# A change to a kernel

A Trainium2 kernel in raw Bass. Each change is traced through the code before it is run; then its result is given, and at the end why.

## The inputs

From the reference program:

~~~python
D_MODEL = 1024
BATCH = 1
SEQ = 512
DEPTH = 1
POOL_WINDOWS = (2, 4, 8, 16)
POOL_GROUPS = len(POOL_WINDOWS)
POOL_GROUP_W = 128
POOL_W = POOL_GROUPS * POOL_GROUP_W
N_HEADS = 8
HEAD_DIM = 64
N_KV_GROUPS = 2
HEADS_PER_GROUP = N_HEADS // N_KV_GROUPS
ATTN_W = N_HEADS * HEAD_DIM
KV_W = N_KV_GROUPS * HEAD_DIM
N_KV_SLOTS = 6
N_NSA_BRANCHES = 3
CMP_BLOCK = 32
CMP_STRIDE = 16
CMP_HIDDEN = 128
SEL_BLOCK = 64
N_SELECT = 16
WINDOW = 512
QUERY_CHUNK = 16
ROPE_THETA = 500000.0
ROT_DIM = HEAD_DIM // 4
N_MERGE = 2
D_FF = 2816
CONV_WIDTH = 3
IN_W = POOL_W + ATTN_W + N_KV_SLOTS * KV_W + N_HEADS * N_NSA_BRANCHES + N_MERGE * D_MODEL
RMS_EPS = 1e-6
NEG_INF = -1e30
SEL_FORCE = 1e9
DEPTH_2 = 2
CHUNK = 64
Q_BLOCK = 128
EPS = 1e-6
GLA_HEADS = 4
GLA_DK = 64
GLA_DV = 128
GLA_RANK = 16
GLA_TAU = 16.0
DSA_HEADS = 4
DSA_HD = 128
IDX_HEADS = 8
IDX_HD = 64
TOPK_MAX = 256
DIFF_HEADS = 4
DIFF_HD = 64
BR_W = 512
N_BRANCH = 3
N_IN = int(sum(SIZES))
F32 = jnp.float32
def setup_inputs(seed=0):
    out = dict(first_inputs(seed))
    for name, value in second_inputs(seed + 1).items():
        if name != "x":
            out[name + "_2"] = value
    return out
def setup_inputs(seed=0):
    import zlib
    import numpy as np
    out = dict(_drawn_inputs(seed))
    spreads = {}
    factors = {'q_norm_g': 8.0,
     'k_norm_g': 8.0,
     'conv_b': 8.0,
     'norm_g_2': 2.858,
     'gla_ba_2': 2.958,
     'gla_norm_g_2': 7.579,
     'dsa_qn_g_2': 8.0,
     'dsa_kn_g_2': 8.0,
     'diff_qn_g_2': 8.0,
     'diff_kn_g_2': 8.0,
     'diff_lq1_2': 3.294,
     'diff_lk1_2': 8.0,
     'diff_lk2_2': 8.0}
    for name, (base, spread) in spreads.items():
        noise = np.random.default_rng([zlib.crc32(name.encode()), seed]).standard_normal(out[name].shape)
        drawn = base * np.exp(spread * noise) if base else spread * noise
        out[name] = jnp.asarray(drawn.astype(out[name].dtype))
    for name, factor in factors.items():
        out[name] = (out[name] * factor).astype(out[name].dtype)
    return out
~~~

## The kernel

This version passes the check below. Parts that the changes do not touch are left out, as marked.

~~~python
from contextlib import ExitStack
import numpy as np
import concourse.bass as bass
from concourse import mybir
F32 = mybir.dt.float32
F32R = mybir.dt.float32r
BF16 = mybir.dt.bfloat16
I32 = mybir.dt.int32
ALU = mybir.AluOpType
ACT = mybir.ActivationFunctionType
AX = mybir.AxisListType
P = 128
S = 512
D = 1024
KT = D // P
# ... lines 16 to 36 left out
V_QG, V_KG = 124, 125
# ... lines 38 to 72 left out
IN_FOUR = [(i, half) for half in range(2) for i in range(QT)]
IN_TWO = [(2 * pair + i, half) for pair in range(2) for half in range(2) for i in range(2)]
# ... lines 75 to 83 left out
def two_block_kernel(nc, x_in, pos_in, w_in, vec_in, cst_in, msk_in, cmpw_in, small_in, out):
    with ExitStack() as ctx:
        def sb(name, shape, dt):
            return ctx.enter_context(nc.sbuf_tensor(name, shape, dt))
        def sem(name):
            return ctx.enter_context(nc.semaphore(name))
        xT = sb("xT", [P, KT, S], F32)
        hhi, hlo = sb("hhi", [P, KT, S], F32R), sb("hlo", [P, KT, S], F32R)
# ... lines 92 to 99 left out
        pp = [ctx.enter_context(nc.psum_tensor(f"pp{i}", [P, S], F32)) for i in range(2)]
        ps = [ctx.enter_context(nc.psum_tensor(f"ps{i}", [P, S], F32)) for i in range(2)]
        pt = [ctx.enter_context(nc.psum_tensor(f"pt{i}", [P, S], F32)) for i in range(2)]
# ... lines 103 to 123 left out
        ident, ones, suf = (con(c, P) for c in (C_ID, C_ONE, C_SUF))
        idb = msk[:, M_ID:M_ID + P]
        raw_in = [sem(f"raw_in{i}") for i in range(2)]
        w_hi, w_lo = sem("w_hi"), sem("w_lo")
        mm_done, a_free = sem("mm_done"), sem("a_free")
        evac = sem("evac")
        const_in = sem("const_in")
# ... lines 131 to 136 stand in the diff
        sq_ready, sq_acc, ss_done, root_ready = sem("sq_ready"), sem("sq_acc"), sem("ss_done"), sem("root_ready")
        inv_ready, inv_spread, t_ready = sem("inv_ready"), sem("inv_spread"), sem("t_ready")
        h_free, nrm_hi, nrm_lo = sem("h_free"), sem("nrm_hi"), sem("nrm_lo")
        ik_scaled, vn_in = sem("ik_scaled"), sem("vn_in")
        post = sem("post")
        rope_red, rope_sin = sem("rope_red"), sem("rope_sin")
        cmp_in, blk_ready, hid_done, hid_out = sem("cmp_in"), sem("blk_ready"), sem("hid_done"), sem("hid_out")
# ... lines 144 to 150 left out
        part_hi = sem("part_hi")
# ... lines 152 to 155 left out
        x_ready = sem("x_ready")
        y_ready, y_lo, m_lo = sem("y_ready"), sem("y_lo"), sem("m_lo")
# ... lines 158 to 193 left out
        def dve_conv(dve, c, slot):
            dve.wait_ge(w_hi, c + 1)
            nc.vector.tensor_tensor(wlo[:, slot, :], wraw[:, slot, :], whi[:, slot, :].bitcast(F32),
                                    ALU.subtract).then_inc(w_lo, 1)
# ... lines 198 to 215 left out
        def pe_tile(pe, t, par, product):
            if not (isinstance(t, int) and t < 2):
                pe.wait_ge(evac, t - 1)
            product(pp[par]).then_inc(mm_done, 1)
        def pe_fm(pe, name, l, h, kt, cols, ready=None, late=None, only=None, first=0):
            c0, n, t0, per = section(name, l)
            par0, slot0 = par_of(name, l)
            def body(j):
                for k in range(min(2, n)):
# ... lines 225 to 228 left out
                    if late is not None:
                        t = t0 + (2 * j + k) * per
                        for part in late:
                            for m in range(per):
                                if part is late[0]:
                                    pe.wait_ge(evac, t + m - 1)
# ... lines 235 to 245 left out
                                if part is late[1]:
                                    last.then_inc(mm_done, 1)
# ... lines 248 to 281 left out
        def pe_tile_part(pe, name, l, n, part, parts):
            c0, _, t0, per = section(name, l)
            par0, slot0 = par_of(name, l)
            k, m = n // per, n % per
            if part == 0:
                pe.wait_ge(w_hi, c0 + k + 1)
                pe.wait_ge(evac, t0 + n - 1)
            wh, wl = weights((slot0 + k) % 2, KT, 256)
            size = KT // parts
            cc = slice(m * P, m * P + P)
            last = high_first(pe, c0 + k, pp[(par0 + n) % 2][:, :], [
                ((wh[:, x, cc], wl[:, x, cc]), (hhi[:, x, :], hlo[:, x, :]), lambda: None)
                for x in range(part * size, part * size + size)], False, part == 0, part == parts - 1)
            if part == parts - 1:
                last.then_inc(mm_done, 1)
        def par_of(name, l):
            c, _, t, _ = section(name, l)
            return t % 2, c % 2
        def act_tiles(act, name, l, evacuate, only=None):
            c0, n, t0, per = section(name, l)
            par0, slot0 = par_of(name, l)
            def body(j):
                for k in range(min(2, n)):
                    for m in range(per):
                        t = t0 + (2 * j + k) * per + m
                        act.wait_ge(mm_done, t + 1)
                        evacuate(pp[(par0 + k * per + m) % 2], (2 * j + k) * per + m, m).then_inc(evac, 1)
# ... lines 309 to 313 left out
        def is_last(name, l):
            return name == "wout2" and l == LAYERS - 1
# ... lines 316 to 318 left out
        def dve_next(dve, name, l, after=None):
            c0, n, t0, per = section(name, l)
            _, slot0 = par_of(name, l)
# ... lines 322 to 332 left out
            if n == 0:
                return wv(2048 + 512 * k, S)
            return wv(norm_at(n, 2), S) if k == 0 else wv(norm_at(n, k % 2), S)
        def gain(n, k):
            return col((V_MIX, V_FFN, V_N2, V_N2 + 8)[n] + k)
        def normed(n, k):
            return wv(8192 + 512 * k, S) if n == 1 else xT[:, k, :]
# ... lines 340 to 353 stand in the diff
                                           in1=hhi[:, k, :].bitcast(F32), op0=ALU.mult,
                                           op1=ALU.subtract).then_inc(xg_lo, 1)
        def pool_squares(pool, n):
            acc = squares(n, 0)
            for k in range(1, KT):
                pool.wait_ge(sq_ready, KT * n + k + 1)
                pool.drain()
                nc.gpsimd.tensor_tensor(acc, acc, squares(n, k), ALU.add).then_inc(sq_acc, 1)
        def pe_raw(pe, n, name, l, j, step, width=P):
            c0, _, t0, per = section(name, l)
            par0, slot0 = par_of(name, l)
# ... lines 365 to 367 left out
            if t0 + j >= 4:
                pe.wait_ge(evac, t0 + j - 1)
            wh, wl = weights((slot0 + k) % 2, KT, 256)
            cc = slice(m * P, m * P + width)
            if m == 0:
                last = high_first(pe, c0 + k, pp[(par0 + j) % 2][0:width, :], [
                    ((wh[:, x, cc], wl[:, x, cc]), (hhi[:, x, :], hlo[:, x, :]),
                     lambda x=x: pe.wait_ge(xg_lo, KT * n + x + 1) if step == 0 else None)
                    for x in range(KT)], False, True, True)
            for x in range(KT if m > 0 else 0):
                last = three(pp[(par0 + j) % 2][0:width, :], (wh[:, x, cc], wl[:, x, cc]), (hhi[:, x, :], hlo[:, x, :]),
# ... lines 379 to 381 left out
            last.then_inc(mm_done, 1)
# ... lines 383 to 399 left out
        def act_root(act, n):
            act.wait_ge(ss_done, n + 1)
            nc.scalar.activation(stat[:, 40:44], ps[0][:, 0:QT], ACT.Sqrt, scale=1.0 / D,
                                 bias=con(C_EPS)).then_inc(root_ready, 1)
        def act_swap(act, n, k):
            if k < KT - 1:
                act.wait_ge(h_free, 7 * n + k + 1)
            else:
                act.wait_ge(mm_done, swap_tile(n) + 1)
            act.wait_ge(t_ready, KT * n + k + 1)
            nc.scalar.activation(hhi[:, k, :], normed(n, k), ACT.Copy).then_inc(nrm_hi, 1)
# ... lines 411 to 428 left out
        def dve_swap(dve, n):
            for k in range(KT):
                dve.wait_ge(nrm_hi, KT * n + k + 1)
                nc.vector.tensor_tensor(hlo[:, k, :], normed(n, k), hhi[:, k, :].bitcast(F32),
                                        ALU.subtract).then_inc(nrm_lo, 1)
# ... lines 434 to 463 left out
        mg_f = [wv(4096 + 512 * j, S) for j in range(6)] + [wv(7424 + 512 * j, S) for j in range(2)]
# ... lines 465 to 475 left out
        mr = [rv(0, 2 * KT * S).rearrange("p (x y s) -> p y x s", y=2, s=S)[:, y, :, :] for y in range(2)]
        mw = [rv(1024, 2 * KT * S).rearrange("p (x y s) -> p y x s", y=2, s=S)[:, y, :, :] for y in range(2)]
        yn = [rv(1024, 4, S), rv(3072, 4, S)]
        MW_X = (4, 5, 6, 7, 0, 1, 2, 3)
# ... lines 480 to 511 left out
        def pe_scores(pe, u, i, q, k, rows, mask):
# ... lines 513 to 515 left out
            bank = ps[i % 2]
            three(bank[:, 0:w], [x[rows, i * P:i * P + P] for x in q], [x[rows, 0:w] for x in k], True, False)
            at, mk = mask(i)
            nc.tensor.matmul(bank[:, at:w], idb, mk, start=False, stop=True).then_inc(sc_ready, 1)
# ... lines 520 to 589 left out
        def dve_pt_pair(dve, s, kb):
            w = S - P * kb
            for g in range(2):
                dve.wait_ge(pt_hi, 8 * s + 2 * kb + g + 1)
                nc.vector.tensor_tensor(pt_r[g][1][:, KOFF[kb]:KOFF[kb] + w], pt[g][:, 0:w],
                                        pt_r[g][0][:, KOFF[kb]:KOFF[kb] + w].bitcast(F32),
                                        ALU.subtract).then_inc(pt_lo, 1)
# ... lines 597 to 622 left out
        def dve_pt(dve, v, kb):
            w = S - P * kb
            dve.wait_ge(pt_hi, 4 * v + kb + 1)
            nc.vector.tensor_tensor(pt_r[v % 2][1][:, KOFF[kb]:KOFF[kb] + w], pt[kb % 2][:, 0:w],
                                    pt_r[v % 2][0][:, KOFF[kb]:KOFF[kb] + w].bitcast(F32),
                                    ALU.subtract).then_inc(pt_lo, 1)
# ... lines 629 to 635 left out
        def split_pool(pool, parts, src):
            nc.gpsimd.tensor_copy(parts[0], src)
            pool.drain()
            return nc.gpsimd.tensor_tensor(parts[1], src, parts[0].bitcast(F32), ALU.subtract)
        def copy_to(dst, func=ACT.Copy, **kw):
            return lambda bank, n, m: nc.scalar.activation(tile(dst, n), bank[:, :], func, **kw)
        def tile(v, n):
            return v[:, n, :] if isinstance(n, int) else v[:, bass.ds(n, 1), :].rearrange("p a s -> p (a s)")
        def gated_add(dve, t0, first, gate, branch, n, par, merged_tile):
            dve.wait_ge(evac, t0 + n + 1)
            if first:
                nc.vector.tensor_tensor(merged_tile, gate, branch[:, par, :], ALU.mult).then_inc(post, 1)
            else:
                nc.vector.tensor_tensor(branch[:, par, :], gate, branch[:, par, :], ALU.mult)
                dve.drain()
                nc.vector.tensor_tensor(merged_tile, merged_tile, branch[:, par, :], ALU.add).then_inc(post, 1)
        def act_branch(act, name, l, post0, branch, also=None):
            c0, n, t0, per = section(name, l)
            par0, slot0 = par_of(name, l)
            for k in range(n):
                for m in range(4):
                    tt = 4 * k + m
                    act.wait_ge(mm_done, t0 + tt + 1)
                    if tt >= 2:
                        act.wait_ge(post, post0 + tt - 1)
                    nc.scalar.activation(branch[:, m % 2, :], pp[(par0 + m) % 2][:, :], ACT.Copy).then_inc(evac, 1)
# ... lines 662 to 664 left out
        def pe_branch(pe, name, l, operand, ready):
            c0, n, t0, per = section(name, l)
            par0, slot0 = par_of(name, l)
            for k in range(n):
# ... lines 669 to 671 left out
                for m in range(4):
                    def product(bank):
                        if m == 0:
                            return high_first(pe, c0 + k, bank[:, :], [
                                ((wh[:, x, 0:P], wl[:, x, 0:P]), (y[0][:, x, :], y[1][:, x, :]), lambda x=x: ready(k, x))
                                for x in range(4)], False, True, True)
                        for x in range(4):
                            cc = slice(m * P, m * P + P)
                            last = three(bank[:, :], (wh[:, x, cc], wl[:, x, cc]), (y[0][:, x, :], y[1][:, x, :]),
                                         x == 0, x == 3)
                        return last
                    pe_tile(pe, t0 + 4 * k + m, (par0 + m) % 2, product)
        def act_out(act, name, l, dst, norm):
# ... lines 685 to 706 stand in the diff
            nc.vector.tensor_tensor(tile(xT, n), tile(xT, n), tile(src, n), ALU.add).then_inc(x_ready, 1)
        def y_rows(g):
            return slice(64 * g, 64 * g + 64)
        U1 = 16
        PAIRS = 8
        FF = [0, 8, 16]
        FF_ORDER = [([], []), ([], []), ([0], []), ([1], []), ([2], [3]), ([4], [5]), ([6], []), ([7], [])]
# ... lines 714 to 717 left out
        def pe_tm_tile(pe, name, l, n, first=0, end=KT, ready=None):
            c0, _, t0, _ = section(name, l)
            par0, slot0 = par_of(name, l)
# ... lines 721 to 723 left out
            pe.wait_ge(evac, t0 + n - 1)
            wh, wl = weights((slot0 + k) % 2, KT, 256)
            tt = slice(i * P, i * P + P)
            for x in range(first, end):
                if ready is not None:
                    ready(x)
                last = three(pp[(par0 + n) % 2][:, 0:256], (hhi[:, x, tt], hlo[:, x, tt]), (wh[:, x, :], wl[:, x, :]),
                             x == 0, x == KT - 1)
            if end == KT:
                last.then_inc(mm_done, 1)
        def act_tm_tile(act, name, l, n, dst, func=ACT.Copy, convert=True):
            c0, _, t0, _ = section(name, l)
            par0, slot0 = par_of(name, l)
            act.wait_ge(mm_done, t0 + n + 1)
            src = pp[(par0 + n) % 2][:, 0:256]
            if len(dst.shape) == 3:
                src = src.rearrange("p (h d) -> p h d", h=2)
            nc.scalar.activation(dst, src, func).then_inc(evac, 1)
            if n % QT == QT - 1 and convert:
                act_next(act, name, l, c0 + n // QT, (slot0 + n // QT) % 2)
        def wide_bank(name, l, i):
            par0, _ = par_of(name, l)
            return po[i] if name in FOUR_BANKS and i < 2 else pp[(par0 + i) % 2]
        def pe_wide(pe, name, l, p, first=0, end=4, ready=None):
            c0, _, t0, _ = section(name, l)
            _, slot0 = par_of(name, l)
            four = name in FOUR_BANKS
            i, half = (IN_FOUR if four else IN_TWO)[p]
            if first == 0:
                if i == 0:
                    pe.wait_ge(w_hi, c0 + half + 1)
                if half == 0:
                    pe.wait_ge(evac, t0 + i - (3 if four else 1))
            wh, wl = weights((slot0 + half) % 2, 4, 512)
# ... lines 758 to 762 left out
            if end == 4 and half == 1:
                last.then_inc(mm_done, 1)
            if end == 4 and half == 0 and i == QT - 1:
                last.then_inc(a_free, 1)
        def act_wide(act, name, l, i, dst, func=ACT.Copy):
            act.wait_ge(mm_done, section(name, l)[2] + i + 1)
            src = wide_bank(name, l, i)[:, :]
            if len(dst.shape) == 3:
                src = src.rearrange("p (h d) -> p h d", h=4)
            nc.scalar.activation(dst, src, func).then_inc(evac, 1)
        def act_after_first(act, name, l):
            act.wait_ge(a_free, 1 if l is None else 2 + len(WIDE) * l + WIDE.index(name))
# ... lines 775 to 790 left out
        def act_t(act, n, dst, bank, gain):
            act.wait_ge(t_done, n + 1)
            nc.scalar.activation(dst, bank[:, :], ACT.Copy, scale=gain).then_inc(t_hi, 1)
        def dve_t(dve, n, parts, bank, gain):
            dve.wait_ge(t_hi, n + 1)
            nc.vector.scalar_tensor_tensor(out=parts[1], in0=bank[:, :], scalar=gain, in1=parts[0].bitcast(F32),
                                           op0=ALU.mult, op1=ALU.subtract).then_inc(t_lo, 1)
# ... lines 798 to 828 left out
        def act_relu(act, l, p):
            i, e = 1 + p // 4, 24 * l + 2 * p
            for g in range(2):
# ... lines 832 to 834 left out
                nc.scalar.activation(relu_f[(e + g) % 4][:, 0:P * (i + 1)], ps[g][:, 0:P * (i + 1)], ACT.Relu,
                                     scale=inv8[:, i:i + 1]).then_inc(ix_relu, 1)
        def dve_accumulate(dve, l, p):
            i, e = 1 + p // 4, 24 * l + 2 * p
            w, sc = P * (i + 1), sc_f[1 + p // 4]
            for g in range(2):
# ... lines 841 to 845 left out
                else:
                    dve.drain()
                    nc.vector.scalar_tensor_tensor(out=sc, in0=r, scalar=iw_f[:, i, hd:hd + 1], in1=sc,
                                                   op0=ALU.mult, op1=ALU.add).then_inc(ix_acc, 1)
# ... lines 850 to 926 left out
        D_BANKS = (po[0], po[1], ps[0], ps[1])
        def pe_layer(pe, l):
# ... lines 929 to 931 left out
            for p in range(12):
                pe_wide(pe, "bq" if p < 8 else "bk", l, p % 8, ready=h_ready(pe, 2 + l) if p in (0, 4) else None)
                if p == 1:
                    pe.wait_ge(evac, section("ikg", l)[2] + 1)
# ... lines 936 to 1039 left out
            pe_fm(pe, "gq", l, h, KT, 256)
# ... lines 1041 to 1052 left out
            for c in range(8 + 1):
# ... lines 1054 to 1067 left out
                if c >= 1:
# ... lines 1069 to 1072 left out
                    for hd in range(4):
                        rows, at = y_rows(hd % 2), P * (hd // 2)
                        bank = D_BANKS[2 * ((c - 1) % 2) + hd % 2]
                        last = nc.tensor.matmul(bank[:, at:at + P], gq_f[rows, hd // 2, P * i:P * i + P],
                                                st_f[(c - 1) % 2][rows, hd // 2, :],
                                                start=True, stop=True)
                    last.then_inc(gla_o, 1)
            pe_fm(pe, "agate", l, h, KT, 256, only=0)
            pe.wait_ge(y_scaled, 8 * l + 8)
            for x in range(4):
# ... lines 1083 to 1089 stand in the diff
        def act_layer(act, l):
            n0 = 2 + l
            c0, _, t0, _ = section("ikg", l)
            par0, slot0 = par_of("ikg", l)
            act.wait_ge(mm_done, t0 + 1)
            for half in range(2):
                nc.scalar.activation(ik_f[y_rows(half), :], pp[par0][0:64, :], ACT.Copy)
            nc.scalar.activation(alr_f[64:72, :], pp[par0][64:72, :], ACT.Copy)
            nc.scalar.activation(alr_f[0:16, :], pp[par0][96:112, :], ACT.Copy)
            act.drain().then_inc(evac, 1)
            act_root(act, n0)
            act_next(act, "ikg", l, c0, slot0)
            c0, _, t0, _ = section("iq", l)
            par0, slot0 = par_of("iq", l)
            def query_high(n):
                act.wait_ge(mm_done, t0 + n + 1)
                nc.scalar.activation(iqr[0][:, n, :], pp[(par0 + n) % 2][:, :], ACT.Copy).then_inc(part_hi, 1)
# ... lines 1107 to 1110 left out
            nc.scalar.activation(ikr[0], ik_f, ACT.Copy).then_inc(part_hi, 1)
# ... lines 1112 to 1125 left out
            for x in range(4):
                nc.scalar.activation(xT[:, 4 + x, :], q_tm_l[:, x, :], ACT.Square).then_inc(ln_sq, 1)
# ... lines 1128 to 1131 left out
            for x in range(4):
                nc.scalar.activation(xT[:, x, :], k_tm_l[:, x, :], ACT.Square).then_inc(ln_sq, 1)
# ... lines 1134 to 1138 left out
            nc.scalar.activation(ln_root[:, 0:32], ln_ss[:, 0:32], ACT.Sqrt, scale=1.0 / P,
# ... lines 1140 to 1142 left out
            c0, _, t0, _ = section("bz", l)
            par0, slot0 = par_of("bz", l)
            for n in range(4):
# ... lines 1146 to 1148 left out
                act.wait_ge(mm_done, t0 + n + 1)
                nc.scalar.activation(z_b[:, n, :], pp[(par0 + n) % 2][:, :], ACT.Silu).then_inc(evac, 1)
                if n % 2 == 1:
                    act_next(act, "bz", l, c0 + n // 2, (slot0 + n // 2) % 2)
            for s in range(4 + 1):
                for i in range(QT):
# ... lines 1155 to 1167 left out
                    t, half = IN_TWO[p]
# ... lines 1169 to 1189 left out
            nc.scalar.activation(ln_root, ln_ss, ACT.Sqrt, scale=1.0 / 64, bias=con(C_EPS)).then_inc(ln_rt, 1)
# ... lines 1191 to 1198 left out
            c0, _, t0, _ = section("cgate", l)
            par0, slot0 = par_of("cgate", l)
            for s in range(4 + 1):
                for i in range(QT):
# ... lines 1203 to 1216 left out
                    if s < 4 and i % 2 == 1:
                        m = 2 * s + i // 2
                        act.wait_ge(mm_done, t0 + m + 1)
                        nc.scalar.activation(gate_c[m], pp[(par0 + m) % 2][:, :], ACT.Copy).then_inc(evac, 1)
# ... lines 1221 to 1254 left out
            for c in range(8 + 1):
                t, half = IN_TWO[c] if c < 8 else (0, 0)
# ... lines 1257 to 1261 left out
                if c >= 1:
                    i, rows = (c - 1) // 2, y_rows((c - 1) % 2)
                    act.wait_ge(gla_o, 8 * l + c)
                    for g in range(2):
                        bank = D_BANKS[2 * ((c - 1) % 2) + g]
                        dst = a_f[rows, i, :].rearrange("p (h g d) -> p h g d", h=2, g=2)[:, :, g, :]
# ... lines 1268 to 1290 left out
                act_tiles(act, "wout2", l, copy_to(prod_f))
# ... lines 1292 to 1310 left out
        def dve_branch(dve, name, l, b, also=None):
            c0, n, t0, per = section(name, l)
            _, slot0 = par_of(name, l)
# ... lines 1314 to 1321 left out
        def dve_layer(dve, l):
            p0 = PART1 + PART_LAYER * l
            _, _, t0, _ = section("iq", l)
            par0, _ = par_of("iq", l)
# ... lines 1326 to 1524 left out
        def pool_layer(pool, l):
# ... lines 1526 to 1532 left out
            def low_part(c):
                pool.wait_ge(w_hi, c + 1)
                nc.gpsimd.tensor_tensor(wlo[:, c % 2, :], wraw[:, c % 2, :], whi[:, c % 2, :].bitcast(F32),
                                        ALU.subtract).then_inc(w_lo, 1)
            c0 = section("bq", l)[0]
            pool.wait_ge(w_lo, c0 + 1)
            for k in range(-1, 12):
                low_part(c0 + k + 2)
                if k == 6:
                    pool.wait_ge(evac, section("bgate", l)[2])
# ... lines 1543 to 1549 left out
            pool.wait_ge(evac, section("bbr", l)[2])
# ... lines 1551 to 1567 left out
            pool.wait_ge(evac, section("agate", l)[2])
            for i in range(QT):
                nc.gpsimd.tensor_tensor(a_f[:, i, :], a_f[:, i, :], z_a[:, i, :], ALU.mult).then_inc(o_gated, 1)
            for x in range(KT):
                pool.wait_ge(part_hi, p0 + 9 + x + 1)
                nc.gpsimd.tensor_tensor(mr[1][:, x, :], merged[:, x, :], mr[0][:, x, :].bitcast(F32),
                                        ALU.subtract).then_inc(m_lo, 1)
# ... lines 1575 to 1579 left out
        def act_ff(act, r, k):
            n = sum(ROUNDS[:r]) + k
            act.wait_ge(ff_prod, n + 1)
            nc.scalar.activation(mr[0][:, k, :], gp_f[:, k, :], ACT.Copy).then_inc(ff_hi, 1)
        @block.tensor
        def _(pe):
# ... lines 1586 to 1590 left out
            for x in range(KT):
# ... lines 1592 to 1595 left out
                pe.wait_ge(xg_lo, x + 1)
                for m in range(2):
                    cc = slice(m * P, m * P + P)
                    last = three(po[m][:, :], (wh[:, x, cc], wl[:, x, cc]), (hhi[:, x, :], hlo[:, x, :]), x == 0, x == KT - 1)
                    if x == KT - 1:
                        last.then_inc(mm_done, 1)
# ... lines 1602 to 1631 left out
            for t in range(4):
                bank = (pt[0], pt[1], ps[0], ps[1])[t]
# ... lines 1634 to 1658 left out
            for i in range(QT):
                bank = pt[i // 2][:, 256 * (i % 2):256 * (i % 2) + 256]
                for t in range(4):
                    nc.tensor.matmul(bank.rearrange("p (g t n) -> p g t n", g=2, t=4)[:, :, t, :],
                                     q_f[:, t, i * P:i * P + P], kcd, start=(t + i % 2 == 0), stop=False)
                seen = msk[:, M_CMP + 32 * i:M_CMP + 32 * i + 32].unsqueeze(1).broadcast_to([P, 8, 32])
                last = nc.tensor.matmul(bank, idb, seen, start=False, stop=(i % 2 == 1))
# ... lines 1666 to 1668 left out
            pe.wait_ge(evac, t0 + 1)
# ... lines 1670 to 1698 left out
                if s == 0:
                    pe.wait_ge(cs_p, 1)
                    for g in range(2):
                        for i in range(QT):
                            last = nc.tensor.transpose(pt[g][:, i * P:i * P + P], cp_f[:, i, g, :], ident)
                        last.then_inc(ct_done, 1)
            pe_pv_pair(pe, PAIRS - 1, 3)
# ... lines 1706 to 1712 stand in the diff
            for r in range(3):
                pe_fm(pe, f"up{r}", None, h, KT, 256, h_ready(pe, 1) if r == 0 else None, first=(r == 0))
                pe_fm(pe, f"down{r}", None, mr, ROUNDS[r], 256,
                      lambda x: pe.wait_ge(ff_lo, FF[r] + x + 1), late=(range(ROUNDS[r] - 1), [ROUNDS[r] - 1]))
            for l in range(LAYERS):
                pe_layer(pe, l)
        @block.scalar
        def _(act):
            act.wait_ge(warm, 1)
            nc.scalar.activation(stat[:, 61:62], stat[:, 60:61], ACT.Copy)
            def first_high(c, half):
                act.wait_ge((w_begun if half == 0 else raw_in)[c], 16)
                cols = slice(1024 * half, 1024 * half + 1024)
                nc.scalar.activation(whi[:, c, cols], wraw[:, c, cols], ACT.Copy).then_inc(w_first, 1)
                if half == 1:
# ... lines 1728 to 1730 left out
            for k in range(KT):
                act.wait_ge(x_in_sem[k // 2], 16)
                nc.scalar.activation(hhi[:, k, :], xT[:, k, :], ACT.Copy, scale=gain(0, k)).then_inc(xg_hi, 1)
# ... lines 1734 to 1737 left out
            for k in (0, 4, 1, 5, 2, 6, 3, 7):
                nc.scalar.activation(squares(0, k), xT[:, k, :], ACT.Square).then_inc(sq_ready, 1)
# ... lines 1740 to 1742 left out
            c0, _, t0, _ = section("u")
            par0, slot0 = par_of("u", None)
            for n in range(4):
                act.wait_ge(mm_done, t0 + n + 1)
                nc.scalar.activation(u_f[:, n, :], (po[0], po[1], pp[0], pp[1])[n][:, :], ACT.Copy).then_inc(evac, 1)
# ... lines 1748 to 1752 left out
            c0, _, t0, _ = section("cmp")
            par0, slot0 = par_of("cmp", None)
            for n in range(2):
# ... lines 1756 to 1758 left out
                act.wait_ge(mm_done, t0 + n + 1)
                nc.scalar.activation(kcv_f[:, n, :], pp[(par0 + n) % 2][:, :], ACT.Copy).then_inc(evac, 1)
# ... lines 1761 to 1798 left out
            c0, _, t0, _ = section("vsw")
            par0, slot0 = par_of("vsw", None)
            for n in range(4):
                act_tm_tile(act, "vsw", None, n, v_f[:, n, :])
                if n == 1:
                    for t in range(4):
                        act.wait_ge(tq_done, t + 1)
                        nc.scalar.activation(q_f[:, t, :], (pt[0], pt[1], ps[0], ps[1])[t][:, :], ACT.Copy,
                                             scale=col(V_QG)).then_inc(q_out, 1)
            for b in range(2):
                act.wait_ge(tk_done, b + 1)
                nc.scalar.activation(kr[b][0], po[b][:, :], ACT.Copy, scale=col(V_KG + 1 + b)).then_inc(tk_hi, 1)
            act.wait_ge(small_done, 1)
            for g in range(2):
                last = nc.scalar.activation(kcd[y_rows(g), 32 * g:32 * g + N_CMP], pt[0][y_rows(g), 0:N_CMP], ACT.Copy,
                                            scale=col(V_KG)[y_rows(g), :])
# ... lines 1815 to 1827 left out
            for s in range(PAIRS + 1):
                for i in range(QT):
# ... lines 1830 to 1835 left out
                    if s < PAIRS and i % 2 == 1:
                        m = 2 * s + i // 2
                        act.wait_ge(mm_done, t0 + m + 1)
                        nc.scalar.activation(mg_f[m], pp[(par0 + m) % 2][:, :], ACT.Copy).then_inc(evac, 1)
# ... lines 1840 to 1854 left out
            for x in range(4):
                nc.scalar.activation(yn[0][:, x, :], q_f[:, x, :], ACT.Copy).then_inc(part_hi, 1)
# ... lines 1857 to 1859 left out
            def merge_high(x):
                act.wait_ge(post, (12 if x < 4 else 8) + x % 4 + 1)
                nc.scalar.activation(mw[0][:, x, :], mg_f[x], ACT.Copy).then_inc(part_hi, 1)
            for k in range(n):
                for m in range(4):
                    tt = 4 * k + m
                    act.wait_ge(mm_done, t0 + tt + 1)
                    if tt >= 2:
                        act.wait_ge(post, tt - 1)
                    nc.scalar.activation(br_f[:, m % 2, :], pp[(par0 + m) % 2][:, :], ACT.Copy).then_inc(evac, 1)
# ... lines 1870 to 1913 left out
        def dve_cmp_scale(dve, cp):
# ... lines 1915 to 1926 left out
            for x in range(2):
                part = cp[:, 16 * x:16 * x + 16, :]
# ... lines 1929 to 1961 left out
        def dve_window(dve, g, w):
            src = u_f[:, g, :]
            cur, span, bufs = src, 1, [xT[:, 6, :], xT[:, 7, :]]
            while span < w:
                dst = bufs[0] if cur is not bufs[0] else bufs[1]
# ... lines 1967 to 1977 left out
        def _(dve):
# ... lines 1979 to 1988 left out
            def first_low(c, half):
                dve.wait_ge(w_first, 2 * c + half + 1)
# ... lines 1991 to 2035 left out
            dve.wait_ge(evac, section("cmp")[2] + 2)
            nc.vector.tensor_tensor(kcv_f, kcv_f, ps[1][:, :].unsqueeze(1).broadcast_to([P, 2, S]), ALU.mult)
            dve.drain()
            for kv in range(2):
                for odd in range(2):
                    for g in range(2):
                        src = kcv_f[y_rows(g), kv, :]
# ... lines 2043 to 2048 left out
            for x in range(4):
                lo_g, hi_g = col(V_ROPE + ROT * x, 8), col(V_ROPE + ROT * x + 8, 8)
                for y, (table, gain) in enumerate(((cos_t, lo_g), (sin_t, hi_g), (cos_t, hi_g), (sin_t, lo_g))):
                    if x == 0 or x >= 2:
                        dst = rope_t[(0, 3, 1, 2)[x]][y]
                    else:
                        dst = rope_t[3][y]
# ... lines 2056 to 2069 left out
            for i in range(QT):
                dve.wait_ge(tm_squared, i + 1)
                nc.vector.tensor_reduce(hss[:, 8 * i:8 * i + 8], tm_sq[i % 2].rearrange("p (h d) -> p h d", d=64), AX.X,
                                        ALU.add).then_inc(tm_summed, 1)
# ... lines 2074 to 2083 left out
            for x in range(2):
                dve.wait_ge(tm_squared, 5 + x)
                nc.vector.tensor_reduce(hss[:, 32 + 8 * x:40 + 8 * x], tm_sq[x].rearrange("p (h d) -> p h d", d=64), AX.X,
                                        ALU.add).then_inc(tm_summed, 1)
            dve.wait_ge(tm_squared, 7)
            nc.vector.tensor_reduce(hss[0:N_CMP, 48:50], kc_sq[0:N_CMP, :].rearrange("p (h d) -> p h d", d=64), AX.X,
                                    ALU.add).then_inc(tm_summed, 1)
# ... lines 2091 to 2105 left out
            for b in range(2):
                dve.wait_ge(tk_hi, b + 1)
                nc.vector.scalar_tensor_tensor(out=kr[b][1], in0=po[b][:, :], scalar=col(V_KG + 1 + b),
                                               in1=kr[b][0].bitcast(F32), op0=ALU.mult,
                                               op1=ALU.subtract).then_inc(kr_ready, 1)
            cp = wv(T, 32, 32)
            for x in range(2):
# ... lines 2113 to 2117 left out
                nc.vector.tensor_tensor(cp[:, 16 * x:16 * x + 16, :], c3, mx.unsqueeze(2).broadcast_to([P, 16, 32]),
                                        ALU.subtract).then_inc(cs_sub, 1)
            dve_next(dve, "nsag", None)
            c0, n, t0, per = section("mg")
            _, slot0 = par_of("mg", None)
            for s in range(PAIRS + 1):
                for i in range(QT):
# ... lines 2125 to 2136 left out
                    if s == 0 and i == 1:
                        dve_cmp_scale(dve, cp)
                    if s == PAIRS:
                        dve.wait_ge(pool_out, i + 1)
                        nc.vector.tensor_tensor(yp[1][:, i, :], u_f[:, i, :], yp[0][:, i, :].bitcast(F32),
                                                ALU.subtract).then_inc(yp_lo, 1)
                if s < PAIRS:
# ... lines 2144 to 2153 stand in the diff
            dve_inverse(dve, 1)
            for r in range(3):
                c0, n, t0, per = section(f"up{r}")
                if r == 0:
                    dve_conv(dve, c0 + 2, c0 % 2)
                    dve_normed(dve, 1)
                    dve_swap(dve, 1)
                    dve_conv(dve, c0 + 3, (c0 + 1) % 2)
                for k in range(ROUNDS[r]):
                    if r == 0 and k < 2:
                        dve.wait_ge(evac, t0 + 2 * k + 2)
# ... lines 2165 to 2169 left out
                    dve.wait_ge(evac, t0 + 2 * k + 1)
                    nc.vector.tensor_scalar(y, gp, col(V_CONVW + 2 * FF_TILES + ft), None, ALU.mult)
                    dve.drain()
                    nc.vector.scalar_tensor_tensor(out=y[:, 1:S], in0=gp[:, 0:S - 1], scalar=col(V_CONVW + FF_TILES + ft),
                                                   in1=y[:, 1:S], op0=ALU.mult, op1=ALU.add)
                    dve.drain()
                    nc.vector.scalar_tensor_tensor(out=y[:, 2:S], in0=gp[:, 0:S - 2], scalar=col(V_CONVW + ft),
                                                   in1=y[:, 2:S], op0=ALU.mult, op1=ALU.add)
                    dve.drain()
                    nc.vector.tensor_scalar(y, y, col(V_CONVB + ft), None, ALU.add).then_inc(ff_conv, 1)
                    dve.wait_ge(evac, t0 + 2 * k + 2)
# ... lines 2181 to 2188 left out
                if r < 2:
                    dve_next(dve, f"down{r}", None, lambda n, t: dve_add_x(dve, dn_f, n, t))
# ... lines 2191 to 2195 left out
        def _(pool):
            nc.gpsimd.memset(stat[:, 60:61], 0.0).then_inc(warm, 1)
            for k in range(1, 4):
                pool.wait_ge(sq_ready, 2 * k + 1)
                pool.drain()
                last = nc.gpsimd.tensor_tensor(squares(0, 0), squares(0, 0), squares(0, k), ALU.add)
# ... lines 2202 to 2204 left out
            pool.wait_ge(evac, section("vsw")[2] + 4)
# ... lines 2206 to 2211 left out
                    pool.wait_ge(ex_done, 16 * (t - 1))
                pool.wait_ge(q_out, t + 1)
                split_pool(pool, qr[t % 2], q_f[:, t, :]).then_inc(ring_in, 1)
            for t in range(1, 4):
                q_parts(t)
            stage_end(pool, "pool")
            for x in range(4):
# ... lines 2219 to 2225 stand in the diff
            pool_squares(pool, 1)
            for r in range(3):
                for k in range(ROUNDS[r]):
                    n = sum(ROUNDS[:r]) + k
                    pool.wait_ge(ff_hi, n + 1)
                    nc.gpsimd.tensor_tensor(mr[1][:, k, :], gp_f[:, k, :], mr[0][:, k, :].bitcast(F32),
                                            ALU.subtract).then_inc(ff_lo, 1)
# ... lines 2233 to 2236 left out
        def _(sp):
            sp.dma_start(vec[:, :], vec_in).then_inc(gain_in, 16)
            for k in range(4):
# ... lines 2240 to 2243 left out
                sp.dma_start(xT[:, 2 * k:2 * k + 2, :], x_in[:, 2 * k:2 * k + 2, :]).then_inc(x_in_sem[k], 16)
# ... lines 2245 to 2254 left out
            for k in range(4):
                sp.wait_ge(x_ready, 5 * KT + 2 * k + 2)
                sp.dma_start(out[:, 2 * k:2 * k + 2, :], xT[:, 2 * k:2 * k + 2, :]).then_inc(out_done, 16)
# ... lines 2258 to 2285 left out
    for m, half in ((a["w_pool_out"][0], 0), (a["w_pool_out"][0], 1), (nsa_out, 1), (nsa_out, 0)):
# ... lines 2287 to 2331 left out
    for i, gain in enumerate([a["q_norm_g"][0], *a["k_norm_g"][0]]):
# ... lines 2333 to 2406 left out
~~~

## The check

Each version is built for the chip and then run in the instruction-level simulator with its race detector on. The run must end, and the outputs must be finite and agree with the reference within bounds. A version can fail by a data race, a semaphore race, a deadlock, NaN or inf, wrong values, a read of memory that it has not written, or a refusal by the build. The simulator fills memory that was never written with NaN and refuses most reads of bytes that still belong to an earlier tile.

## Change 1, to the kernel above

~~~diff
--- before.py
+++ after.py
@@ -131,6 +131,7 @@
         stage = {e: sem(f"stage_{e}") for e in ("pe", "act", "dve", "pool")}
         x_in_sem = [sem(f"x_in{i}") for i in range(4)]
         late_in, warm = sem("late_in"), sem("warm")
+        x_half, xg_half, m_lo2 = sem("x_half"), sem("xg_half"), sem("m_lo2")
         w_begun, gain_in, zeros_in = [sem(f"w_begun{i}") for i in range(2)], sem("gain_in"), sem("zeros_in")
         w_first, w_half, sq_two, msk_done = sem("w_first"), sem("w_half"), sem("sq_two"), sem("msk_done")
         xg_hi, xg_lo = sem("xg_hi"), sem("xg_lo")
@@ -340,14 +341,29 @@
         def swap_tile(n):
             name, l, at = (("cmp", None, 1), ("up0", None, 3), ("iq", 0, 3), ("iq", 1, 3))[n]
             return section(name, l)[2] + at
-        def act_raw(act, n, k):
+        HALVES = slice(0, 256), slice(256, 512)
+        def act_high(act, n, k):
+            if k == 7:
+                act.wait_ge(x_half, n)
+                nc.scalar.activation(hhi[:, k, HALVES[0]], xT[:, k, HALVES[0]], ACT.Copy, scale=gain(n, k)).then_inc(xg_half, 1)
+            part = HALVES[1] if k == 7 else slice(0, S)
             act.wait_ge(x_ready, KT * ((0, 0, 3, 4)[n]) + k + 1)
-            nc.scalar.activation(hhi[:, k, :], xT[:, k, :], ACT.Copy, scale=gain(n, k)).then_inc(xg_hi, 1)
+            nc.scalar.activation(hhi[:, k, part], xT[:, k, part], ACT.Copy, scale=gain(n, k)).then_inc(xg_hi, 1)
+        def act_square(act, n, k):
             if k >= 3:
                 act.wait_ge(sq_acc, 7 * n + k - 2)
             nc.scalar.activation(squares(n, k), xT[:, k, :], ACT.Square).then_inc(sq_ready, 1)
             if n >= 2 and k % 4 == 3:
                 act.dma_start(out[:, k - 3:k + 1, :], xT[:, k - 3:k + 1, :]).then_inc(x_kept, 16)
+        def dve_last(dve, n, t, bank):
+            dve.wait_ge(mm_done, t + 1)
+            for half, signal in zip(HALVES, (x_half, x_ready)):
+                nc.vector.tensor_tensor(xT[:, 7, half], xT[:, 7, half], bank[:, half], ALU.add).then_inc(signal, 1)
+            for half, hi, count, lo in zip(HALVES, (xg_half, xg_hi), (n, KT * n + KT), (evac, xg_lo)):
+                dve.wait_ge(hi, count)
+                nc.vector.scalar_tensor_tensor(out=hlo[:, 7, half], in0=xT[:, 7, half], scalar=gain(n, 7),
+                                               in1=hhi[:, 7, half].bitcast(F32), op0=ALU.mult,
+                                               op1=ALU.subtract).then_inc(lo, 1)
         def dve_raw(dve, n, k):
             dve.wait_ge(xg_hi, KT * n + k + 1)
             nc.vector.scalar_tensor_tensor(out=hlo[:, k, :], in0=xT[:, k, :], scalar=gain(n, k),
@@ -685,22 +701,30 @@
             c0, _, t0, _ = section(name, l)
             par0, slot0 = par_of(name, l)
             for n in range(KT):
-                act.wait_ge(mm_done, t0 + n + 1)
-                nc.scalar.activation(dst[:, n, :], pp[(par0 + n) % 2][:, :], ACT.Copy).then_inc(evac, 1)
+                if n < 7:
+                    act.wait_ge(mm_done, t0 + n + 1)
+                    nc.scalar.activation(dst[:, n, :], pp[(par0 + n) % 2][:, :], ACT.Copy).then_inc(evac, 1)
                 if n in (1, 3, 5):
                     act_next(act, name, l, c0 + n // 2, (slot0 + n // 2) % 2)
-                act_raw(act, norm, n)
+                act_high(act, norm, n)
+                if n == 7:
+                    act_square(act, norm, 6)
+                if n != 6:
+                    act_square(act, norm, n)
                 if n == 7:
                     act_next(act, name, l, c0 + 3, (slot0 + 3) % 2)
         def dve_out(dve, name, l, src, norm):
             c0, _, t0, _ = section(name, l)
-            _, slot0 = par_of(name, l)
+            par0, slot0 = par_of(name, l)
             for n in range(KT):
-                dve_add_x(dve, src, n, t0 + n)
+                if n < 7:
+                    dve_add_x(dve, src, n, t0 + n)
                 if n in (1, 3, 5):
                     dve_conv(dve, c0 + n // 2 + 2, (slot0 + n // 2) % 2)
-                dve_raw(dve, norm, n)
+                if n < 7:
+                    dve_raw(dve, norm, n)
                 if n == 7:
+                    dve_last(dve, norm, t0 + n, pp[(par0 + n) % 2])
                     dve_conv(dve, c0 + 5, (slot0 + 3) % 2)
         def dve_add_x(dve, src, n, t):
             dve.wait_ge(evac, t + 1)
@@ -1083,7 +1107,7 @@
                 pe_t_tokens(pe, D_BANKS[x], a_f, x)
             pe_fm(pe, "agate", l, h, KT, 256, only=1)
             pe_branch(pe, "abr", l, lambda k: ya, lambda k, x: pe.wait_ge(t_lo, tb + 12 + x + 1))
-            pe_fm(pe, "wout2", l, mr, KT, 256, lambda x: pe.wait_ge(m_lo, KT * (1 + l) + x + 1),
+            pe_fm(pe, "wout2", l, mr, KT, 256, lambda x: pe.wait_ge(m_lo, 4 + KT * l + x + 1),
                   late=(range(6), range(6, 8)))
             if l == LAYERS - 1:
                 stage_end(pe, "pe")
@@ -1706,7 +1730,7 @@
             stage_end(pe, "pe")
             pe_branch(pe, "merge1", None, lambda k: yp if k < 2 else yn,
                       lambda k, x: pe.wait_ge(yp_lo if k < 2 else y_lo, x + 1))
-            pe_fm(pe, "wout", None, mw, KT, 256, lambda x: pe.wait_ge(m_lo, MW_X.index(x) + 1),
+            pe_fm(pe, "wout", None, mw, KT, 256, lambda x: pe.wait_ge(m_lo, x - 3) if x >= 4 else pe.wait_ge(m_lo2, x + 1),
                   late=(MW_X[0:4], MW_X[4:8]))
             for j in range(4):
                 pe_raw(pe, 1, "up0", None, j, j)
@@ -2144,10 +2168,15 @@
                     dve_scale_pair(dve, s, 3, 4).then_inc(p_ready, 1)
             stage_end(dve, "dve")
             c0, n, t0, per = section("merge1")
+            def merged_low(x):
+                dve.wait_ge(part_hi, 8 + x + 1)
+                nc.vector.tensor_tensor(mw[1][:, x, :], mg_f[x], mw[0][:, x, :].bitcast(F32), ALU.subtract).then_inc(m_lo2, 1)
             for k in range(4):
                 for m in range(4):
                     j = (0, 4, 4, 0)[k] + m
                     gated_add(dve, t0, k < 2, mg_f[j] if k < 2 else mg_f[8 + j], br_f, 4 * k + m, m % 2, mg_f[j])
+                for x in range(4) if k == 3 else []:
+                    merged_low(x)
                 dve_conv(dve, c0 + k + 2, (c0 + k) % 2)
             dve.wait_ge(x_back, 16)
             dve_out(dve, "wout", None, prod_f, 1)
@@ -2219,7 +2248,7 @@
                 pool.wait_ge(part_hi, x + 1)
                 nc.gpsimd.tensor_tensor(yn[1][:, x, :], q_f[:, x, :], yn[0][:, x, :].bitcast(F32),
                                         ALU.subtract).then_inc(y_lo, 1)
-            for j, x in enumerate(MW_X):
+            for j, x in enumerate(MW_X[0:4]):
                 pool.wait_ge(part_hi, 4 + j + 1)
                 nc.gpsimd.tensor_tensor(mw[1][:, x, :], mg_f[x], mw[0][:, x, :].bitcast(F32),
                                         ALU.subtract).then_inc(m_lo, 1)
~~~

### Trace

1. The diff, hunk by hunk.
 - Three semaphores are added: `x_half`, `xg_half`, `m_lo2`.
 - `act_raw` becomes `act_high` plus `act_square`. For k=7 the high part is made in column halves 0:256 and 256:512. `dve_last` is new: it adds tile 7 into `xT` straight from a `pp` bank, then makes `hlo[:, 7]` in halves, signalling `evac` and `xg_lo`.
 - `act_out` drops the copy of tile 7 and moves square 6 behind high 7. `dve_out` drops `dve_add_x` and `dve_raw` for tile 7.
 - The `wout2` operand wait becomes `m_lo >= 4 + KT*l + x + 1`.
 - The `wout` wait is split between `m_lo` (x>=4) and `m_lo2` (x<4).
 - DVE gets `merged_low` for x=0..3 after k=3 of `merge1`, and Pool's loop shrinks to `MW_X[0:4]`.

2. Counts of the half semaphores. `dve_out` is printed for norm 1; the tables `(0, 0, 3, 4)[n]` and `swap_tile` show norms 2 and 3 following. Each call increments `x_half` once, so it reads 1, 2, 3, and ACT waits `x_half >= n`: equal. `xg_half` likewise. Norm 1 sees `x_ready` reach 7 by `dve_add_x` and 8 by the second add. ACT needs 0+8. Norm 2 needs 24+8, after wout, down0, down1 and this one. `xg_hi` gets one increment for k=7 (the second half), and DVE waits KT*n+8, which is 16 for n=1. The counts agree.

3. Does DVE read its own unfinished write? The Trainium skill's VectorE page warns that the pipeline drain alone does not make a same-engine read-after-write safe. Half 0: add, then `x_half`, then the ACT copy, then `xg_half`, then the DVE wait. Half 1: add, then `x_ready`, ACT, `xg_hi`, DVE wait. Each read passes through a completion signal of the add it needs. `xT` and `hhi` are both covered.

4. Who owns the `pp` bank? For tile t0+7 PE signals `mm_done` t0+8 and `dve_last` waits `t + 1` = t0+8. The bank is `pp[(par0 + 7) % 2]`, the index the removed ACT copy used. ACT no longer reads it. PE's next tile, j=0 of `up0`, goes to the other bank after `evac >= t0_up - 1`, which is t0+7. Tile j=1 reuses the DVE bank and waits `evac >= t0+8`. That increment hangs on the first low-part instruction, which follows both adds on DVE's queue, and its `xg_half` wait follows add 0. Add 1 is the instruction just ahead; the skill calls that queue strict FIFO. Reuse also follows PE tile j=0, which needs `xg_lo`, signalled after `xg_hi`, which ACT gives only after add 1's `x_ready`. No bank conflict is left.

5. For tile 7 `evac` is now incremented by DVE, among ACT's increments. Could an ACT increment stand in for DVE's? Before it: tile 6's ACT increment precedes ACT's first-half copy, whose `xg_half` releases DVE, so DVE's comes later. After it: ACT's next increment needs `mm_done` of the next section's tile 0, and `pe_raw` at step 0 waits `xg_lo >= KT*n + 8`. That is signalled by the DVE instruction behind the `evac` one. So the values t0+7, t0+8, t0+9 have fixed authors.

6. Squares. At n=6 no square is made. At n=7 the order is high 7, square 6, square 7, so `sq_ready` still counts in k order. Square 6 overwrites square 4's buffer and waits `sq_acc >= 7n+4`, meaning additions 1 to 4 are done. Square 7 waits 7n+5. Pool's addition 5 needs only square 5. No cycle. The output copy for k=7 sits after square 7, and both halves of tile 7 were awaited on ACT by then. The deferred square reads `xT[:, 6, :]` before `ss_done` can exist, so a later in-place normalization cannot overtake it.

7. Merged low parts. `part_hi` gets 4 from `yn`; the old Pool wait `4 + j + 1` over `MW_X` fixes x=4..7 as 5..8 and x=0..3 as 9..12. DVE's `8 + x + 1` gives 9 to 12. Pool still covers 5 to 8 and raises `m_lo` to 4. PE waits `x - 3` = 1..4 for x=4..7 and `m_lo2` 1..4 for the others. Layer waits start at 4: l=0, x=0 needs 5, which is Pool's first layer increment after 4; l=1, x=0 needs 13, after 4+8. Consistent.

8. Overlap: `mw` x=0..3 covers offsets 1024 to 5119, which is exactly `yn`, still read by `merge1` chunk k=3. Could DVE overwrite it early? `mw[1][0]` is 1536:2048, inside `yn[0]`. DVE waits `part_hi` 9, the ACT write of `mw[0][0]`, itself inside `yn[0]`. Where ACT calls `merge_high(0)` is left out; this change does not touch that call. The old Pool write hung on the same count, and ACT's own write needs the same ordering against PE. Nothing printed puts DVE earlier.

9. `mg_f[x]` is finished by DVE's gated addition with `post` 13+x. `merge_high` waits `12 + x + 1` before signalling `part_hi`, so DVE's read returns through ACT. This also closes the read-after-write.

10. Can DVE stall in `merged_low` while ACT needs it? All four additions of k=3 precede the loop, so `post` reaches 16. ACT's conversion of chunk c0+5 reuses the slot of c0+3, whose low part DVE made at k=1. `dve_conv` of c0+5 comes later, but wout's first two tiles use chunk c0+4, converted at k=2. ACT waits no `w_lo` in printed lines. No cycle.

11. Lost orderings. `prod_f` tile 7 is unwritten and unread on this path; the last layer has its own `copy_to(prod_f)`. ACT's first `prod_f` write follows `mm_done` of wout tile 0, which needs `m_lo2` through the late part, so DVE's reads of `mg_f` are complete. Pool reaches `pool_squares` sooner, but waits `sq_ready` 10 there.

12. Operands: one PSUM input in the add, float32r outputs as in `dve_raw`, all engines permitted. The three semaphores are small against the skill overview's 256, though the total is not printed.

13. No fault stands. The riskiest access is DVE's direct read of `pp` with `evac` shared between engines; `dve.wait_ge(mm_done, t + 1)`, `xg_half` and PE's `xg_lo` wait close it. The forecast is a pass, with doubt left for unseen lines.

Verdict before the run: it passes the check (chance of passing: 83 in 100).

### Result

The version passed the check. It also gave the right result on a Trainium2 chip.

## Why change 1 passed

A near version deadlocked:

~~~text
DeadlockException: Deadlock detected!
simulate(): machine quiescent with 49 timeline(s) still parked — deadlock:
  core 0 I-11864: parked on SemWait { wait: SyncWait { sync_type: semaphore, id: 104, ant_name: Some("mm_done"), wait_mode: sem_ge_imm, wait_value: Some(227), wait_reg: None }, receive_overhead_ns: 8 }
  core 0 I-15299: parked on SemWait { wait: SyncWait { sync_type: semaphore, id: 106, ant_name: Some("evac"), wait_mode: sem_ge_imm, wait_value: Some(227), wait_reg: None }, receive_overhead_ns: 7 }
[cut]
~~~

From that version to this one:

~~~diff
--- before.py
+++ after.py
@@ -1108,5 +1108,5 @@
             pe_fm(pe, "agate", l, h, KT, 256, only=1)
             pe_branch(pe, "abr", l, lambda k: ya, lambda k, x: pe.wait_ge(t_lo, tb + 12 + x + 1))
-            pe_fm(pe, "wout2", l, mr, KT, 256, lambda x: pe.wait_ge(m_lo, KT * (1 + l) + x + 1),
+            pe_fm(pe, "wout2", l, mr, KT, 256, lambda x: pe.wait_ge(m_lo, 4 + KT * l + x + 1),
                   late=(range(6), range(6, 8)))
             if l == LAYERS - 1:
~~~

It holds because the layers' `m_lo` wait was re-based when four of its increments left Pool. Pool's prologue loop is now `for j, x in enumerate(MW_X[0:4])`, so `m_lo` stands at 4 before the layers. DVE's `merged_low` signals the other four parts on `m_lo2`. Pool then adds `KT` = 8 per layer: 5 to 12 in layer 0, 13 to 20 in layer 1. PE's `4 + KT * l + x + 1` asks exactly those values.

The near version kept `KT * (1 + l) + x + 1`, so layer 0 asked 9 to 16. The waits for x = 0 to 3 (9 to 12) can be met, later than needed. The wait for x = 4 needs 13, but layer 0 ends at 12, and the next increment belongs to layer 1, whose work lies behind the stalled `wout2`.

The message prints one timeline parked on `mm_done` 227 and one on `evac` 227. Likely these are the consumers of the first `wout2` tile that PE never finishes. PE's own `m_lo` wait is not among the printed lines.

The rule comes from the code: a `wait_ge` is met only if earlier reachable increments sum to at least its value. The tile-7 path holds through `x_half`, `x_ready`, `xg_half` and `xg_lo`.

The trace in hindsight. The forecast was right. Step 7 decided it: it recounted `m_lo` as 4 before the layers and found "l=0, x=0 needs 5" and "l=1, x=0 needs 13", both correct. It did not work out what the old base would do, and step 13 ranked the shared `evac` as riskiest; the near run points to the `m_lo` base instead. Step 2 inferred the calls for norms 2 and 3, step 8 rested on the left-out call of `merge_high(0)`, step 10 on the unprinted `act_next`, and step 12 on an unprinted semaphore total. The pass settles these for the simulator, and the chip run separately gave the right result.

To carry over. When some increments of a cumulative semaphore move to a new semaphore or engine, recount the base in every later wait on the old one, up to the last trip of each layer.
